# A change to a kernel

A Trainium2 kernel in Tile. Each change is traced through the code before it is run; then its result is given, and at the end why.

## The inputs

From the reference program:

~~~python
D_MODEL = 1024
BATCH = 1
SEQ = 512
DEPTH = 1
GRID_W = 64
CTX_LEN = 256
N_HEADS = 8
HEAD_DIM = 128
D_GDN = N_HEADS * HEAD_DIM
CONV_K = 5
GDN_CHUNK = 64
SGU_GROUPS = 8
SGU_GROUP_DIM = 128
D_SGU = SGU_GROUPS * SGU_GROUP_DIM
SGU_CHUNK = 128
ROWS_PER_CHUNK = SGU_CHUNK // GRID_W
N_EXPERT_GROUPS = 4
EXPERTS_PER_GROUP = 8
N_EXPERTS = N_EXPERT_GROUPS * EXPERTS_PER_GROUP
TOP_K = 2
D_EXPERT = 256
N_MOD = 6
EPS = 1e-6
COL_BETA = 3 * D_GDN
COL_A = COL_BETA + 2 * N_HEADS
COL_Z = COL_A + 2 * N_HEADS
COL_U = COL_Z + D_GDN
COL_V = COL_U + D_SGU
COL_GATE = COL_V + D_SGU
D_IN = COL_GATE + 2 * D_MODEL
kernel_name = 'hybrid_gdn_sgu_hmoe_dit_block'
~~~

The reference program's inputs, by name, type and shape:

~~~text
x: float32 [1, 512, 1024]
c: float32 [1, 1024]
ctx: float32 [1, 256, 1024]
c_ctx: float32 [1024]
ada_w: float32 [1, 1024, 6144]
ada_b: float32 [1, 6144]
norm_mix_g: float32 [1, 1024]
w_in: float32 [1, 1024, 8224]
conv_w: float32 [1, 5, 3072]
a_log: float32 [1, 2, 8]
dt_bias: float32 [1, 2, 8]
gdn_norm_g: float32 [1, 128]
sgu_ln_g: float32 [1, 1024]
sgu_ln_b: float32 [1, 1024]
sgu_w: float32 [1, 8, 128, 128]
sgu_b: float32 [1, 8, 128]
w_branch_a: float32 [1, 1024, 1024]
w_branch_b: float32 [1, 1024, 1024]
w_out: float32 [1, 1024, 1024]
norm_ffn_g: float32 [1, 1024]
router_group_w: float32 [1, 1024, 4]
router_group_b: float32 [1, 4]
router_expert_w: float32 [1, 1024, 32]
router_expert_b: float32 [1, 32]
expert_w1: float32 [1, 32, 1024, 256]
expert_w3: float32 [1, 32, 1024, 256]
expert_w2: float32 [1, 32, 256, 1024]
final_norm_g: float32 [1024]
~~~

## The kernel

This version passes the check below. Parts that the changes do not touch are left out, as marked.

~~~python
from contextlib import ExitStack
import numpy as np
import concourse.bass as bass
import concourse.tile as tile
from concourse import bass_utils, mybir
from concourse import bacc as _bacc
from concourse._compat import with_exitstack
F32 = mybir.dt.float32
F32R = mybir.dt.float32r
I32 = mybir.dt.int32
U32 = mybir.dt.uint32
AF = mybir.ActivationFunctionType
ALU = mybir.AluOpType
PSUM = bass.MemoryType.PSUM
DRAM = bass.MemoryType.DRAM
MUL, ADD, SUB = ALU.mult, ALU.add, ALU.subtract
D = 1024
KT = 8
T = 512
TC = 256
H = 8
NP = 4
NCC, NLC = 2, 4
NCH = NCC + NLC
NM, NML = 2 * NCH, 2 * NLC
CAP = 128
NS, NB, NW = 5, 15, 5
NR = 32 - NS
NL = NR - NB
BASE = CAP * (NS + NB)
YROWS = BASE + 64 * NL
EPS = 1e-6
TZ, TU, TV, TG = 24, 32, 40, 48
def bc(ap, axis, n):
    shape = list(ap.shape)
    idx = [slice(None)] * len(shape)
    idx.insert(axis, None)
    shape.insert(axis, n)
    return ap[tuple(idx)].to_broadcast(shape)
class K:
    def __init__(self, ctx, tc, I, O):
        self.ctx, self.tc, self.nc, self.I, self.O = ctx, tc, tc.nc, I, O
        self.q = 0
        self.chain, self.cpos, self.pace_of = [], 0, 4
    def pool(self, name, bufs=1, space=None, es=None):
        kw = {} if space is None else {"space": space}
        return (es or self.ctx).enter_context(self.tc.tile_pool(name=name, bufs=bufs, **kw))
    def mm3(self, ps, wh, wl, xh, xl, kts=KT, first=True, last=True):
        mm = lambda *a, **k: self.pace(self.nc.tensor.matmul(*a, **k))
        for kt in range(kts):
            mm(ps, wh(kt), xh(kt), start=first and kt == 0, stop=False)
            mm(ps, wh(kt), xl(kt), start=False, stop=False)
            mm(ps, wl(kt), xh(kt), start=False, stop=last and kt == kts - 1)
    ER, ER2, EY, HB = 8, 8, 4, 2
    PIECES, XL = ((0, 32), (32, 48), (48, 64), (64, 96), (96, 128)), (3,)
    PACE, LAG, LEAD = (4, 4, 4, 4), 2, (180, 120, 60, 60)
    def after(self, op, first):
        self.tc.add_manual_dep(op.ins, first.ins.name, mybir.DependencyInfo(mybir.DependencyClass.NoSync, mybir.DependencyReason.DATA),
                               reason="order")
    def pace(self, mm):
        g = int(self.cpos // self.pace_of) - self.LAG
        self.cpos += 1
        if 0 <= g < len(self.chain):
            self.tc.add_manual_dep(mm.ins, self.chain[g].name,
                                   mybir.DependencyInfo(mybir.DependencyClass.NoSync, mybir.DependencyReason.DATA),
                                   reason="scan first")
        return mm
    def consts(self):
        nc, I = self.nc, self.I
        c, k = self.c, self.k
        self.ident = c.tile([128, 128], F32, name="ident")
# ... lines 72 to 74 left out
        self.ones = c.tile([128, 128], F32, name="ones")
        nc.gpsimd.memset(self.ones, 1.0)
        self.mup = c.tile([128, 128], F32, name="mup")
        nc.gpsimd.affine_select(out=self.mup, in_=self.ones, compare_op=ALU.is_ge, fill=0.0, base=0,
                                pattern=[[1, 128]], channel_multiplier=-1)
        self.mdn = c.tile([128, 128], F32, name="mdn")
        nc.gpsimd.affine_select(out=self.mdn, in_=self.ones, compare_op=ALU.is_ge, fill=0.0, base=0,
                                pattern=[[-1, 128]], channel_multiplier=1)
        self.eps = c.tile([128, 1], F32, name="eps")
# ... lines 84 to 87 left out
    def ld(self, name, shape, pool, eng):
        t = pool.tile(shape, F32, name=name)
        eng.dma_start(t, self.I[name])
        return t
    def split(self, hi, lo, src, lo_eng=None):
        nc = self.nc
        a = nc.scalar.copy(hi, src)
        b = (lo_eng or nc.vector).tensor_tensor(lo, src, hi.bitcast(F32), op=SUB)
        return a, b
    def ada_piece(self, r, kt, k, ps, pool, tag, bufs):
        nc = self.nc
        w = pool.tile([128, 2, 512], F32, tag=tag, bufs=bufs, name="adaw")
        (nc.gpsimd if r == 0 and k == 0 else nc.sync).dma_start(w, self.I["adaw"][r, kt, k])
        for g in range(2 * k, 2 * k + 2):
            nc.tensor.matmul(ps[32 * g:32 * g + 32], self.cc_s[:, kt, :], w[:, g % 2, :],
                             start=kt == 0, stop=kt == KT - 1, tile_position=(0, 32 * g))
    def ada_end(self, r, ps, pool):
        nc = self.nc
        sb = pool.tile([128, 512], F32, tag="stage", bufs=2, name="ada_sb")
        self.ada_op = nc.scalar.copy(sb, ps)
        pt = self.ps.tile([128, 4, 128], F32, tag="wx", bufs=2, name="ada_pt")
# ... lines 109 to 111 left out
        m = self.c.tile([128, nr, 16], F32, name=f"mod{r}")
# ... lines 113 to 117 left out
    def ada_rest(self):
        for r in (1, 2):
            ps = self.psc.tile([128, 512], F32, tag="wc", name="ada_ps")
            for kt in range(KT):
                for k in range(2):
                    self.ada_piece(r, kt, k, ps, self.wp, "raw", 3)
                    if kt == KT - 1 and k == 1:
                        self.mods[r] = self.ada_end(r, ps, self.wp)
                    yield
    def rms_rows(self, xt, n, pool, pfx):
        nc = self.nc
        ps = self.ps.tile([128, 512], F32, tag="ms", bufs=2, name=pfx + "ss")
        acc = pool.tile([128, n], F32, name=pfx + "sum")
        for kt in range(KT):
            sq = acc if kt == 0 else pool.tile([128, n], F32, tag=pfx + "sq", bufs=3, name=pfx + "sq")
# ... lines 133 to 136 left out
        r = pool.tile([128, n], F32, tag=pfx + "rstd", name=pfx + "rstd")
# ... lines 138 to 140 left out
    def modulate(self, kt, xt, sc, sh, hi, lo, n, pool, pfx, dve, lo_eng):
        nc = self.nc
        h = pool.tile([128, n], F32, tag=pfx + "mh", bufs=2, name=pfx + "mh")
        if dve:
            nc.vector.tensor_scalar(h, xt[:, kt, :], sc[:, kt:kt + 1], sh[:, kt:kt + 1], op0=MUL, op1=ADD)
        else:
            nc.scalar.activation(h, xt[:, kt, :], AF.Identity, scale=sc[:, kt:kt + 1], bias=sh[:, kt:kt + 1])
        return self.split(hi[:, kt, :], lo[:, kt, :], h, lo_eng)
    def start(self):
        nc, I, c = self.nc, self.I, self.c
        es = ExitStack()
        sp = self.pool("start", es=es)
        xt = sp.tile([128, KT, T], F32, name="xt")
        ct = sp.tile([128, KT, TC], F32, name="ct")
# ... lines 155 to 158 left out
        self.cc_s = c.tile([128, KT, 32], F32, name="cc_s")
        nc.scalar.activation(self.cc_s, self.cc, AF.Silu)
        ps = self.ps.tile([128, 512], F32, tag="wx", bufs=2, name="ada_ps0")
# ... lines 162 to 176 left out
        for k in range(2):
            s = c.tile([128, KT], F32, name=f"sc{k}")
# ... lines 179 to 187 left out
    def wtile(self, src, n=128):
        nc = self.nc
        t = lambda tag, dt, bufs: self.wp.tile([128, KT, 128], dt, tag=tag, bufs=bufs, name=tag)[:, :, :n]
        raw, wh, wl = t("raw", F32, 3), t("wh", F32R, 2), t("wl", F32R, 2)
        nc.sync.dma_start(raw, src)
        self.q += 1
        ops = self.split(wh, wl, raw, nc.gpsimd if self.q % 3 == 0 else nc.vector)
        if self.q <= 2:
            for op, first in zip(ops, self.first[self.q - 1]):
                self.after(op, first)
        return (lambda kt: wh[:, kt, :]), (lambda kt: wl[:, kt, :])
    def proj_x(self, w, ps, hi=None, lo=None):
        hi = self.xhi if hi is None else hi
        lo = self.xlo if lo is None else lo
        self.mm3(ps, w[0], w[1], lambda kt: hi[:, kt, :], lambda kt: lo[:, kt, :])
    def proj_c(self, w, ps):
        self.mm3(ps, w[0], w[1], lambda kt: self.chi[:, kt, :], lambda kt: self.clo[:, kt, :])
    def gates(self):
        nc, c = self.nc, self.c
        es = ExitStack()
        gp = self.pool("gates", es=es)
        w = self.wtile(self.I["wba"], 48)
        px = self.ps.tile([128, 512], F32, tag="wx", bufs=2, name="ba_x")
        pc = self.psc.tile([128, 256], F32, tag="wc", name="ba_c")
        self.proj_c(w, pc[0:48])
        self.proj_x(w, px[0:48])
        raw = gp.tile([48, TC + T], F32, name="ba_raw")
        nc.scalar.copy(raw[:, :TC], pc[0:48])
        nc.scalar.copy(raw[:, TC:], px[0:48])
        pt = self.ps.tile([128, NCH, 32], F32, tag="ms", bufs=2, name="ba_t")
# ... lines 218 to 221 left out
        a = gp.tile([128, 8, NCH, 2], F32, name="a")
        nc.vector.tensor_tensor(by_n(a), cols(0), bc(self.dtb, 1, NCH), op=ADD)
        beta = c.tile([128, 8, NCH, 2], F32, name="beta")
        nc.scalar.activation(by_n(beta), cols(1), AF.Sigmoid)
        self.beta = beta
        W = NCH * 16
        fl = lambda t: t.rearrange("p x n h -> p (x n h)")
        ab = gp.tile([128, W], F32, name="ab")
        nc.scalar.activation(ab, fl(a), AF.Abs)
        e = gp.tile([128, W], F32, name="e")
        nc.scalar.activation(e, ab, AF.Exp, scale=-1.0)
        z = gp.tile([128, W], F32, name="z")
# ... lines 234 to 236 left out
        z2 = gp.tile([128, W], F32, name="z2")
        nc.vector.tensor_tensor(z2, z, z, op=MUL)
        q = gp.tile([128, W], F32, name="qp")
# ... lines 240 to 244 left out
        sp = gp.tile([128, 8, NCH, 2], F32, name="sp")
        nc.vector.scalar_tensor_tensor(fl(sp), q, 2.0, ab, op0=MUL, op1=ADD)
        na = c.tile([128, 8, 2], F32, name="na")
        nc.scalar.activation(na, self.alog, AF.Exp)
        nc.vector.tensor_scalar(na, na, -1.0, None, op0=MUL)
        g = gp.tile([128, 8, NCH, 2], F32, name="g")
        nc.vector.tensor_tensor(g, sp, bc(na, 2, NCH), op=MUL)
        M = NP * NM
        gg = g.rearrange("p x n h -> p (x n h)")
        pg = self.ps.tile([128, 2, M], F32, tag="ms", bufs=2, name="pg")
        pl = self.ps.tile([128, 2 * M], F32, tag="ms", bufs=2, name="pl")
# ... lines 256 to 258 left out
        tile = lambda pool, name: pool.tile([128, 2, NP, NM], F32, name=name)
# ... lines 260 to 267 left out
        dl = gp.tile([128, 2, M], F32, name="dl")
# ... lines 269 to 274 left out
        self.rowsd = self.dp.tile([2, 2, M, 128], F32, name="rowsd")
        for i, t in enumerate((Gf, flat(eG))):
            pr = self.ps.tile([M, 2, 128], F32, tag="ms", bufs=2, name="pr")
            for k in range(2):
                nc.tensor.transpose(pr[:, k, :], t[:, k], self.ident)
            rs = gp.tile([M, 2, 128], F32, tag="rs", bufs=2, name="rs")
# ... lines 281 to 283 left out
    def rows(self, i, k, q, m0):
        return bc(self.rowsd[i, k, NM * q + m0:NM * q + NM].rearrange("m t -> (m t)"), 0, 128)
    def conv(self, ps, n, ct, out, eng=None):
        nc = self.nc
        eng = eng or nc.vector
        acc = self.cp.tile([128, 512], F32, tag="acc", bufs=2, name="acc")
        w = lambda d: self.convw[:, ct, d:d + 1]
        nc.scalar.activation(acc[:, :n], ps[:, :n], AF.Copy, scale=w(2))
        for d in (0, 1, 3, 4):
            o = d - 2
            lo, hi = max(0, -o), n - max(0, o)
            eng.scalar_tensor_tensor(acc[:, lo:hi], ps[:, lo + o:hi + o], w(d), acc[:, lo:hi], op0=MUL, op1=ADD)
        nc.scalar.activation(out, acc[:, :n].rearrange("p (n t) -> p n t", t=128), AF.Silu)
    def pair_front(self, q):
        nc, P, O, F = self.nc, self.hq[q % 2], self.hp, self.fp
        kT = P.tile([128, NM, 128], F32, tag="kT", name="kT")
        vt = P.tile([128, NM, 128], F32, tag="vt", name="vt")
        qT = F.tile([128, NML, 128], F32, tag="qT", name="qT")
        by_head = lambda t: t.rearrange("p (n h) t -> p n h t", h=2)
        gr = F.tile([128, 2, NM, 128], F32, tag="gr", name="gr")
# ... lines 304 to 307 left out
        E = gr[:, 1]
        nc.vector.tensor_tensor(E, gr[:, 0], gr[:, 1], op=ALU.min)
        nc.scalar.activation(E, E, AF.Exp)
        for kind, base in (("k", 8), ("v", 16), ("q", 0)):
            t = by_head({"k": kT, "q": qT, "v": vt}[kind])
            for h in range(2):
                ct = base + 2 * q + h
                w = self.wtile(self.I["win"][ct])
                if kind != "q":
                    pc = self.psc.tile([128, 256], F32, tag="wc", name="pc")
                    self.proj_c(w, pc)
                px = self.ps.tile([128, 512], F32, tag="wx", bufs=2, name="px")
# ... lines 320 to 328 left out
            if kind == "v":
                for g in range(0, NM, 4):
                    pt = self.ps.tile([128, 4, 128], F32, tag="ms", bufs=2, name="ptv")
# ... lines 332 to 335 left out
        ktok = O.tile([128, NM, 128], F32, tag="ktok", name="ktok")
        for g in range(0, NM, 4):
            pt = self.ps.tile([128, 4, 128], F32, tag="ms", bufs=2, name="pt")
# ... lines 339 to 341 left out
        qd = O.tile([128, 2, NML, 128], F32, tag="qd", name="qd")
# ... lines 343 to 345 left out
        sq = O.tile([128, 2, NML, 128], F32, tag="S", name="sq")
        nc.scalar.activation(sq[:, 0], qT, AF.Square)
        ps = self.ps.tile([128, NML], F32, tag="ms", bufs=2, name="pss")
        for j in range(NML):
            nc.tensor.matmul(ps[:, j:j + 1], sq[:, 0, j, :], self.ones[:, 0:1], start=True, stop=True)
        cq = P.tile([128, NML], F32, tag="cq", name="cq")
        nc.vector.tensor_scalar(cq, ps, EPS, 128.0 * EPS, op0=ADD, op1=MUL)
        S = O.tile([128, 2, NML, 128], F32, tag="S", name="S")
        for g in range(0, NML, 4):
            pq = self.ps.tile([128, 4, 128], F32, tag="ms", bufs=2, name="pq")
# ... lines 356 to 361 left out
    def k_side(self, P, q, kT, gr, E):
        nc = self.nc
        ss = P.tile([128, NM], F32, tag="ssk", name="ssk")
        for g in range(0, NM, 4):
            pt = self.ps.tile([128, 4, 128], F32, tag="ms", bufs=2, name="pks")
# ... lines 367 to 370 left out
        n1 = P.tile([128, NM], F32, tag="n1", name="n1")
# ... lines 372 to 374 left out
        cf = P.tile([128, 3, 2, NM], F32, tag="cf", name="cf")
# ... lines 376 to 380 left out
        L = gr[:, 0]
# ... lines 382 to 384 left out
        for g in range(0, NM, 4):
            pk = self.ps.tile([128, 4, 128], F32, tag="ms", bufs=2, name="pk")
# ... lines 387 to 391 left out
    def subst(self, L):
        nc = self.nc
        ld = self.dp.tile([128, NM, 128], F32, tag="Ld", bufs=2, name="Ld")
        nc.sync.dma_start(ld, L)
        X = self.xp.tile([112, 32, 32], F32, tag="X", name="X")
        XT = self.xp.tile([112, 32, 32], F32, tag="XT", name="XT")
# ... lines 398 to 408 left out
        for j in range(1, 31):
            m = 31 - j
            tmp = self.xp.tile([112, 384], F32, tag="xtmp", bufs=1, name="xtmp")
# ... lines 412 to 415 left out
        XT = self.xp.tile([112, 32, 32], F32, tag="XT", name="XT2")
        nc.scalar.copy(XT, X.rearrange("p r c -> p c r"))
        td = self.dp.tile([2, 112, 32, 32], F32, tag="Td", bufs=2, name="Td")
# ... lines 419 to 421 left out
    def inverse(self, q, L, td):
        nc = self.nc
        U = self.Tm[q % 2]
        A = self.xp.tile([128, NM, 32], F32, tag="A", name="A")
        AT = self.xp.tile([128, NM, 64], F32, tag="XT", name="AT")
# ... lines 427 to 441 left out
        pq = self.ps.tile([128, NM, 32], F32, tag="ms", bufs=2, name="pqt")
# ... lines 443 to 448 left out
        Q = self.xp.tile([128, NM, 32], F32, tag="xtmp", bufs=1, name="Q")
        nc.scalar.copy(Q, pq)
        pu = self.ps.tile([128, NM, 32], F32, tag="ms", bufs=2, name="pun")
# ... lines 452 to 457 left out
        put = self.ps.tile([128, NM, 32], F32, tag="ms", bufs=2, name="put")
# ... lines 459 to 470 left out
        Q = self.xp.tile([128, NM, 64], F32, tag="X", name="Q64")
        for n0, nn in ((0, 8), (8, 4)):
            pq = self.ps.tile([128, 8, 64], F32, tag="ms", bufs=2, name="pqh")
# ... lines 474 to 479 left out
        for n0, nn in ((0, 8), (8, 4)):
            pu = self.ps.tile([128, 8, 64], F32, tag="ms", bufs=2, name="puh")
# ... lines 482 to 490 left out
    def scan_step(self, c, step, d):
# ... lines 492 to 500 left out
        pc = self.psc.tile([128, 2, 2, 128], F32, tag=f"ch{d}", bufs=1, name="pch")
        pk, pv = pc[:, 0], pc[:, 1]
        if st is None:
            R = c["vtok"][:, ms[0]:ms[1] + 1]
        else:
            if not last:
                dec = P.tile([128, 2, 128], F32, tag=f"dec{d}", name="dec")
# ... lines 508 to 511 left out
            R = P.tile([128, 2, 128], F32, tag=f"R{d}", name="R")
# ... lines 513 to 518 left out
        if not last:
            vd = P.tile([128, 2, 128], F32, tag=f"vd{d}", name="vd")
# ... lines 521 to 525 left out
            ns = P.tile([128, 2, 128], F32, tag=f"st{d}", bufs=2, name="ns")
# ... lines 527 to 530 left out
        if lat:
            j = n - NCC
            vn = P.tile([128, 2, 128], F32, tag=f"vn{d}", name="vn")
            for h, m in enumerate(ms):
                nc.scalar.activation(vn[:, h], pv[:, h], AF.Copy, scale=c["cf"][:, 0, d, m:m + 1])
            if d == 0:
                c["po"], c["end"] = self.psc.tile([128, 2, 2, 128], F32, tag="po", name="po"), None
# ... lines 538 to 551 left out
    def pair_scans(self, c):
        c["o"] = self.hp.tile([128, NML, 128], F32, tag="o", name="o")
        self.chain, self.cpos, self.pace_of = [], -self.LEAD[c["q"]], self.PACE[c["q"]]
        for step in range(NCH):
            for ab in zip(*(self.scan_step(c, step, d) for d in range(2))):
                self.chain += ab
        self.pair_out(c)
    def pair_out(self, c):
        nc, P, q = self.nc, self.hp, c["q"]
        o = c["o"]
        zs = P.tile([128, NLC, 2, 128], F32, tag="S", name="zs")
        for h in range(2):
            nc.sync.dma_start(zs[:, :, h, :], self.zd[q][:, h].rearrange("p (n t) -> p n t", t=128))
        r = P.tile([128, NML], F32, tag="orr", name="orr")
        for g in range(2):
            sq = self.psc.tile([128, 4, 128], F32, tag="po", name="osq")
# ... lines 568 to 575 left out
        for g in range(2):
            pt = self.psc.tile([128, 4, 128], F32, tag="po", name="pyt")
# ... lines 578 to 581 left out
        d = self.dp.tile([128, 2, T], F32, name=f"yd{q}")
# ... lines 583 to 585 left out
    def fill(self, n=1):
        for _ in range(n):
            if self.fills:
                self.fills.pop(0)()
    def col_tile(self, tile_i, dst, func, scale=1.0):
        nc = self.nc
        w = self.wtile(self.I["win"][tile_i])
        px = self.ps.tile([128, 512], F32, tag="wx", bufs=2, name="pcol")
        self.proj_x(w, px)
        t = self.wp.tile([128, 512], F32, tag="stage", bufs=2, name="stage")
# ... lines 596 to 602 left out
    def col_z(self, q, h):
        if q not in self.zd:
            self.zd[q] = self.dp.tile([128, 2, T], F32, name=f"zd{q}")
        self.col_tile(TZ + 2 * q + h, self.zd[q][:, h], AF.Silu)
    def col_gate(self, j):
        self.col_tile(TG + j, self.gd[j], AF.Tanh, 0.5)
    def sgu(self, bp, mp):
        nc, I = self.nc, self.I
        hi = bp.tile([128, 8, T], F32R, name="bhi")
        lo = bp.tile([128, 8, T], F32R, name="blo")
        v = mp.tile([128, 8, 4, 128], F32, name="v")
        wsT = mp.tile([128, 8, 128], F32, name="wsT")
        nc.scalar.dma_start(wsT, I["wst"])
        t2 = mp.tile([128, 8, 128], F32, name="t2")
        nc.scalar.dma_start(t2, bc(I["bs"], 0, 128))
        lng = mp.tile([128, 8], F32, name="lng")
        nc.scalar.dma_start(lng, I["lng"])
        lnb = mp.tile([128, 8], F32, name="lnb")
        nc.scalar.dma_start(lnb, I["lnb"])
        ada = self.ada_rest()
        st = mp.tile([128, 4, 8, 6], F32, name="bst")
        for j in range(8):
            next(ada), next(ada)
            t = self.col_tile(TV + j, None, AF.Gelu_apprx_tanh)
            pt = self.ps.tile([128, 4, 128], F32, tag="wx", bufs=2, name="pvt")
# ... lines 628 to 632 left out
        for g in range(2):
            pr = self.ps.tile([128, 4, 128], F32, tag="ms", bufs=2, name="prs")
# ... lines 635 to 638 left out
        mv = mp.tile([128, 4, 2], F32, name="mv")
        for n in range(4):
            nc.vector.bn_aggr(mv[:, n, :], st[:, n])
        rs = mp.tile([128, 4], F32, name="mrs")
# ... lines 643 to 646 left out
        for g in range(8):
            next(ada), next(ada)
            u = self.col_tile(TU + g, None, AF.Gelu_apprx_tanh)
            pm = self.ps.tile([128, 4, 128], F32, tag="ms", bufs=2, name="pmx")
            for n in range(4):
                nc.tensor.matmul(pm[:, n, :], v[:, g, n, :], wsT[:, g, :], start=True, stop=True)
            t = mp.tile([128, 512], F32, tag="mx", bufs=1, name="mx")
# ... lines 654 to 658 left out
    def load_split(self, srcs, pool):
        nc = self.nc
        hi = pool.tile([128, 8, T], F32R, name="bhi")
        lo = pool.tile([128, 8, T], F32R, name="blo")
        for k, src in enumerate(srcs):
            y = pool.tile([128, T], F32, tag="yl", bufs=2, name="yl")
            nc.scalar.dma_start(y, src)
            self.split(hi[:, k], lo[:, k], y)
        return hi, lo
    def branch(self, j, gate, wsrc, hi, lo, pool):
        nc = self.nc
        sg = pool.tile([128, 512], F32, tag="gv", bufs=2, name="sg")
        nc.sync.dma_start(sg, self.gd[gate])
        w = self.wtile(wsrc)
        pb = self.ps.tile([128, 512], F32, tag="wx", bufs=2, name="pbr")
        self.proj_x(w, pb, hi, lo)
        nc.vector.scalar_tensor_tensor(sg, sg, 1.0, pb, op0=ADD, op1=MUL)
        return sg
    def col_row(self, name, col, pool, rpool=None):
        nc = self.nc
        pt = self.ps.tile([8, 128], F32, tag="ms", bufs=2, name="pcr")
        nc.tensor.transpose(pt, col, self.ident)
        sb = pool.tile([8, 128], F32, tag="crs", bufs=2, name="crs")
        nc.scalar.copy(sb, pt)
        d = self.dp.tile([8, 128], F32, name=name + "d")
        nc.sync.dma_start(d, sb)
        row = (rpool or pool).tile([128, D], F32, name=name)
        nc.sync.dma_start(row, bc(d.rearrange("k p -> (k p)"), 0, 128))
        return row
    def load_wo(self, pool):
        nc = self.nc
        self.wo = []
        for kt in range(KT):
            raw = self.wp.tile([128, D], F32, tag="raw", bufs=3, name="woraw")
            nc.sync.dma_start(raw, self.I["wo"][128 * kt:128 * kt + 128])
            wh = pool.tile([128, D], F32R, name=f"woh{kt}")
            wl = pool.tile([128, D], F32R, name=f"wol{kt}")
            self.split(wh, wl, raw, nc.gpsimd if kt % 3 == 0 else nc.vector)
            self.wo.append((wh, wl))
    def tail_rows(self, pool):
        nc, I = self.nc, self.I
        hm = pool.tile([128, 8], F32, name="hm")
# ... lines 701 to 703 left out
        sc = pool.tile([128, 8], F32, name="sc4")
        nc.vector.scalar_tensor_tensor(sc, self.mods[2][:, 0, 0:8], 1.0, self.gffn, op0=ADD, op1=MUL)
        self.m4 = self.col_row("m4r", sc, pool)
        wr = pool.tile([128, KT, 36], F32, name="wr")
        nc.scalar.dma_start(wr, I["wr"])
        br = pool.tile([128, 36], F32, name="br")
        nc.scalar.dma_start(br, bc(I["br"], 0, 128))
        w3 = pool.tile([128, KT, 36], F32, name="w3")
        nc.gpsimd.tensor_tensor(w3, wr, bc(self.mods[1][:, 0, 8:16], 2, 36), op=MUL)
        nc.gpsimd.tensor_tensor(wr, wr, bc(sc, 2, 36), op=MUL)
        pl = self.ps.tile([128, 36], F32, tag="ms", bufs=2, name="plc")
# ... lines 715 to 718 left out
    def tail_mix(self, RM, R3):
        nc, I, c = self.nc, self.I, self.c
        es = ExitStack()
# ... lines 722 to 726 left out
        lg = self.ep.tile([128, 4, 36], F32, name="lg")
        self.route_tiles()
        h2d = self.dp.tile([T, D], F32, name="h2d")
        def load(n):
            x = op.tile([128, D], F32, tag="x1", bufs=3, name="x1")
            nc.sync.dma_start(x, I["x"][128 * n:128 * n + 128])
            return x
        xs = [load(n) for n in range(3)]
        self.load_parts(self.ER)
        for n in range(4):
            x1 = xs[n] if n < 3 else load(n)
            for h in range(2):
                po = (psq if n % 2 else self.ps).tile([128, 512], F32, tag="wx", bufs=2, name="pwo")
# ... lines 740 to 746 left out
            xT = op.tile([128, KT, 128], F32, tag="xT", bufs=1, name="xT")
            for g in range(2):
                pt = self.ps.tile([128, 4, 128], F32, tag="ms", bufs=2, name="pht")
# ... lines 750 to 756 left out
            pl = self.ps.tile([128, 36], F32, tag="ms", bufs=2, name="plg")
            for kt in range(KT):
                nc.tensor.matmul(pl, xT[:, kt, :], wr[:, kt, :], start=kt == 0, stop=kt == KT - 1)
            ss = op.tile([128, 2], F32, tag="ss2", bufs=2, name="ss2")
            sq = psq.tile([128, D], F32, tag="sq", bufs=1, name="sqx")
# ... lines 762 to 774 left out
        self.xst = self.xs.tile([128, KT, 2 * T + 64], F32, name="xst")
        R3.close()
        nc.gpsimd.memset(self.xst[:, :, 2 * T:], 0.0)
        self.load_parts(self.ER + self.ER2 - 4)
        self.route(lg)
    def route_tiles(self):
        nc, ep = self.nc, self.ep
        self.iot = lambda t, pat, base=0: nc.gpsimd.iota(t, pattern=pat, base=base, channel_multiplier=0,
                                                         allow_small_or_imprecise_dtypes=True)
        self.w8 = ep.tile([128, 8], F32, name="w8")
        self.iot(self.w8, [[-1, 8]], 8)
        self.we = ep.tile([128, 32], F32, name="we")
        self.iot(self.we, [[-1, 32]], 40)
        self.thr = ep.tile([128, 9], F32, name="thr")
        self.iot(self.thr, [[128, 9]])
        self.thrr = ep.tile([128, NR], F32, name="thrr")
        self.iot(self.thrr, [[1, NR]])
        self.ids = ep.tile([128, NR], F32, name="ids")
        self.iot(self.ids, [[1, NR]], NS)
        self.row = ep.tile([128, 128], F32, name="row")
        self.iot(self.row, [[1, 128]])
    def first_max(self, p, w, tag, out=None):
        nc, rp = self.nc, self.ep
        n = p.shape[-1]
        mx = rp.tile([128, 4], F32, name=tag + "m")
        nc.vector.tensor_reduce(mx, p, axis=mybir.AxisListType.X, op=ALU.max)
        eq = rp.tile([128, 4, n], F32, name=tag + "e")
        nc.vector.tensor_tensor(eq, p, bc(mx, 2, n), op=ALU.is_equal)
        nc.vector.tensor_tensor(eq, eq, bc(w, 1, 4), op=MUL)
        if out is None:
            out = rp.tile([128, 4], F32, name=tag + "i")
        nc.vector.tensor_reduce(out, eq, axis=mybir.AxisListType.X, op=ALU.max)
        return mx, out, eq
    def route(self, lg):
        nc, c = self.nc, self.c
        es = ExitStack()
# ... lines 811 to 813 left out
        X = mybir.AxisListType.X
        BF = mybir.dt.bfloat16
# ... lines 816 to 820 left out
        t4 = ap.tile([128, 4, 4, 8], F32, name="t4")
        nc.vector.tensor_tensor(t4, le, bc(geq, 3, 8), op=MUL)
        li = ap.tile([128, 4, 8], F32, name="li")
        nc.vector.tensor_reduce(li, t4.rearrange("p n g e -> p n e g"), axis=X, op=ADD)
        ei = ap.tile([128, 2, 4], F32, name="ei")
# ... lines 826 to 828 left out
        l2, _, _ = self.first_max(li, w8, "b", ei[:, 1])
        nc.vector.scalar_tensor_tensor(ei, bc(gi, 1, 2), 8.0, ei, op0=MUL, op1=ADD)
        e8 = ei.rearrange("p k n -> p (k n)")
        OH = ap.tile([128, 8, 32], BF, name="OH")
        nc.vector.tensor_tensor(OH, bc(we, 1, 8), bc(e8, 2, 32), op=ALU.is_equal)
        LT = ap.tile([128, 8, 32], BF, name="LT")
        nc.vector.tensor_tensor(LT, bc(e8, 2, 32), bc(we, 1, 8), op=ALU.is_gt)
        pr = self.ps.tile([128, 4, 32], F32, tag="ms", bufs=2, name="prk")
# ... lines 837 to 841 left out
        slot = rp.tile([128, 2, 4, 32], F32, name="slot")
        nc.vector.tensor_tensor(slot, OH.rearrange("p (k n) e -> p k n e", k=2), bc(pr, 1, 2), op=MUL)
        pos = rp.tile([128, 2, 4], F32, name="pos")
        nc.vector.tensor_reduce(pos, slot, axis=X, op=ADD)
        pc = self.ps.tile([128, 2, 32], F32, tag="ms", bufs=2, name="pct")
# ... lines 847 to 852 left out
        ge = rp.tile([128, 8, 9], F32, name="ge")
        nc.vector.tensor_tensor(ge, bc(p8, 2, 9), bc(thr, 1, 8), op=ALU.is_ge)
        r8 = rp.tile([128, 8], F32, name="r8")
        nc.vector.tensor_reduce(r8, ge[:, :, 1:8], axis=X, op=ADD)
        nc.vector.scalar_tensor_tensor(r8, r8, -128.0, p8, op0=MUL, op1=ADD)
        ohr = rp.tile([128, 8, 128], BF, name="ohr")
        for i in range(0, 8, 4):
            nc.vector.tensor_tensor(ohr[:, i:i + 4], bc(row, 1, 4), bc(r8[:, i:i + 4], 2, 128), op=ALU.is_equal)
        ohj = rp.tile([128, 8, 8], F32, name="ohj")
        nc.gpsimd.tensor_tensor(ohj, ge[:, :, 0:8], ge[:, :, 1:9], op=SUB)
        jt = rp.tile([128, 2, 8, 8], BF, name="jt")
        for o in range(2):
            nc.gpsimd.tensor_tensor(jt[:, o], ohj, bc(self.tokn[:, o], 2, 8), op=MUL)
        ptk = self.ps.tile([128, 2, 8], F32, tag="ms", bufs=2, name="ptk")
        for i in range(8):
            nc.tensor.matmul(ptk, ohr[:, i, :], jt[:, :, i, :], start=i == 0, stop=i == 7)
        tkf = rp.tile([128, 8], F32, name="tkf")
# ... lines 870 to 872 left out
        win = rp.tile([128, 32], F32, name="win")
        self.after(nc.vector.tensor_scalar(win, self.off, 2.0 * T - 64, None, op0=ALU.min), self.last)
        nc.vector.tensor_copy(self.offi, win[0:1])
        eg = rp.tile([128, 4, 4], F32, name="eg")
        self.after(nc.vector.tensor_tensor(eg, gl, bc(gm, 2, 4), op=SUB), self.last)
        nc.scalar.activation(eg, eg, AF.Exp)
        pg = rp.tile([128, 4], F32, name="pg_")
        nc.vector.tensor_reduce(pg, eg, axis=X, op=ADD)
        e2 = rp.tile([128, 4], F32, name="e2")
        self.after(nc.vector.tensor_tensor(e2, l2, l1, op=SUB), self.last)
# ... lines 883 to 886 left out
        kk = rp.tile([128, NR], F32, name="kk")
        self.after(nc.vector.scalar_tensor_tensor(kk, self.count[:, NS:], 32.0, we[:, NS:], op0=MUL, op1=ADD), self.last)
        rel = rp.tile([128, NR, NR], BF, name="rel")
        nc.vector.tensor_tensor(rel, bc(kk, 1, NR), bc(kk, 2, NR), op=ALU.is_gt)
        rank = rp.tile([128, NR], F32, name="rank")
        nc.vector.tensor_reduce(rank, rel, axis=X, op=ADD)
        nc.vector.tensor_tensor(rel[0:1], bc(self.thrr[0:1], 2, NR), bc(rank[0:1], 1, NR), op=ALU.is_equal)
        trr = rp.tile([1, NR, NR], F32, name="trr")
        def by_rank(i, t):
            nc.vector.tensor_tensor(trr, rel[0:1], bc(t, 1, NR), op=MUL)
            by = rp.tile([1, NR], F32, tag="by", name="by")
            nc.vector.tensor_reduce(by, trr, axis=X, op=ADD)
            nc.vector.tensor_copy(self.byi[i], by)
        by_rank(0, self.ids[0:1])
        for j in range(8):
            if j % 2 == 0:
                two = self.eraw_tile("xg", True).rearrange("p (k d) -> p k d", k=2)
            xg = two[:, j % 2]
            gather = nc.gpsimd.indirect_dma_start(out=xg, out_offset=None, in_=self.h2d,
                                                  in_offset=bass.IndirectOffsetOnAxis(ap=tki[:, j:j + 1], axis=0))
            pt = self.psm.tile([128, 8, 128], F32, tag="p2", bufs=2, name="pxt")
            for k in range(KT):
                nc.tensor.transpose(pt[:, k, :], xg[:, 128 * k:128 * k + 128], self.ident)
            nc.scalar.copy(self.xst[:, 0:4, 128 * j:128 * j + 128], pt[:, 0:4])
            nc.vector.tensor_copy(self.xst[:, 4:8, 128 * j:128 * j + 128], pt[:, 4:8])
        end = rp.tile([1, 32], F32, name="end")
# ... lines 913 to 915 left out
        mx = rp.tile([1, NS - 1], F32, name="mxe")
        nc.vector.tensor_tensor(mx, end[:, 0:NS - 1], end[:, 1:NS], op=ALU.max)
        nc.vector.tensor_copy(self.mxi[:, 0:NS - 1], mx)
        by_rank(1, win[0:1, NS:])
        by_rank(2, end[:, NS:])
        de = rp.tile([128, 32], F32, name="de")
        iot(de, [[CAP, 32]])
        ce = rp.tile([128, 32], F32, name="ce")
        nc.vector.tensor_scalar(ce[:, NS:], rank, float(NB), None, op0=ALU.min)
        nc.vector.tensor_tensor(ce[:, NS:], ce[:, NS:], rank, op=ADD)
        nc.vector.tensor_scalar(de[:, NS:], ce[:, NS:], 64.0, float(CAP * NS), op0=MUL, op1=ADD)
        nc.vector.tensor_scalar(ce, de, float(CAP), None, op0=ADD)
        self.after(nc.gpsimd.tensor_tensor(de, de, win, op=SUB), gather)
        dl = rp.tile([128, 2, 8], F32, name="dl")
# ... lines 930 to 933 left out
        yrow = rp.tile([128, 8], F32, name="yrow")
        nc.vector.tensor_tensor(yrow, p8, dl[:, 0], op=ADD)
        past = rp.tile([128, 8], F32, name="past")
# ... lines 937 to 942 left out
    def moe_setup(self):
        nc, c = self.nc, self.c
        BF = mybir.dt.bfloat16
        self.onesb = c.tile([128, 128], BF, name="onesb")
        nc.gpsimd.memset(self.onesb, 1.0)
        self.lt = c.tile([128, 128], BF, name="lt")
        nc.gpsimd.affine_select(out=self.lt, in_=self.onesb, compare_op=ALU.is_gt, fill=0.0, base=0,
                                pattern=[[1, 128]], channel_multiplier=-1)
        self.tokn = c.tile([128, 2, 8], F32, name="tokn")
        for o, (pat, m) in enumerate((([[0, 8]], 1), ([[0, 2], [128, 4]], 0))):
            nc.gpsimd.iota(self.tokn[:, o], pattern=pat, base=0, channel_multiplier=m, allow_small_or_imprecise_dtypes=True)
        self.gate = c.tile([128, 2, 4], F32, name="gate")
        self.count = c.tile([128, 32], F32, name="count")
        self.off = c.tile([128, 32], F32, name="off")
        self.offi = c.tile([1, 32], I32, name="offi")
        self.cnti = c.tile([1, 32], I32, name="cnti")
        self.mxi = c.tile([1, NS - 1], I32, name="mxi")
        self.byi = [c.tile([1, NR], I32, name=f"byi{i}") for i in range(3)]
        self.posi = c.tile([128, 8], I32, name="posi")
        self.tki = c.tile([128, 8], I32, name="tki")
        self.ysort = self.dp.tile([YROWS + 2 * T, D], F32, name="ysort")
    def define_rows(self):
        nc = self.nc
        v = self.ysort[:BASE].rearrange("(e s r) d -> s r e d", s=4, r=32)
        u = self.ysort[BASE:YROWS].rearrange("(e s r) d -> s r e d", s=2, r=32)
        w = self.ysort[YROWS:].rearrange("(e r) d -> e r d", r=128)
        src = self.I["wo"][0:128]
        src4 = src.rearrange("(r e) d -> r e d", e=4)
        return [lambda b=b, e=e: nc.sync.dma_start(v[b, :, e:min(e + 4, NS + NB)], src4[:, :min(4, NS + NB - e)]) for b in range(1, 4) for e in range(0, NS + NB, 4)] + \
            [lambda e=e: nc.sync.dma_start(u[1, :, e:min(e + 4, NL)], src4[:, :min(4, NL - e)]) for e in range(0, NL, 4)] + \
            [lambda e=e: nc.sync.dma_start(w[e], src) for e in range(2 * T // 128)]
    def eraw_tile(self, name, second=None):
        if second is None:
            i, self.nraw = self.nraw, self.nraw + 1
            second = self.er2 and (i < self.ER + self.ER2 or i % (self.ER + self.ER2) >= self.ER) and i >= self.ER
        if second:
            return self.er2.tile([128, 2048], F32, tag="eraw2", bufs=self.ER2, name=name)
        return self.er.tile([128, 2048], F32, tag="eraw", bufs=self.ER, name=name)
    def units(self):
        big = [(NS + r,) for r in range(NW)]
        small = [(NS + r, NS + r + 1) for r in range(NW, NR, 2)]
        self.U = [(0,)] + [(e, e + 1) for e in range(1, NS, 2)]
        while big or small:
            self.U += big[:1] + small[:2]
            big, small = big[1:], small[2:]
        ins = lambda u: [(e, k) for e in self.U[u] for k in range(2)]
        outs = lambda u: [(e, 2) for e in self.U[u]]
        self.LOADS = ins(0)
        for u in range(1, len(self.U)):
            self.LOADS += ins(u) + outs(u - 1)
        self.LOADS += outs(len(self.U) - 1)
        self.LOADS.sort(key=lambda p: p[0] >= NS)
    def load_parts(self, n):
        nc = self.nc
        while self.loaded < min(n, 96):
            e, k = self.LOADS[self.loaded]
            r = self.eraw_tile("eraw")
            if e < NS:
                nc.sync.dma_start(r, self.I["we"][e, k])
            else:
                if e not in self.eid:
                    self.eid[e] = nc.values_load(self.byi[0][0:1, e - NS:e - NS + 1], engines=(mybir.EngineType.SP,),
                                                 min_val=NS, max_val=31, skip_runtime_bounds_check_because="an expert")
                nc.sync.dma_start(r, self.I["we"][bass.ds(self.eid[e], 1), k].rearrange("o p f -> (o p) f"))
            self.eraw[e, k] = r
            self.loaded += 1
    def window(self, es, past=0):
        nc = self.nc
        n = 128 // len(es)
        xw = self.eh.tile([128, KT, 128], F32, tag="exw", bufs=2, name="exw")
        for i, e in enumerate(es):
            src = self.offi[0:1, e:e + 1] if e < NS else self.byi[1][0:1, e - NS:e - NS + 1]
            o = nc.values_load(src, engines=(mybir.EngineType.DVE,), min_val=0, max_val=2 * T - 64,
                               skip_runtime_bounds_check_because="the windows lie inside the tile")
            nc.vector.tensor_copy(xw[:, :, n * i:n * i + n], self.xst[:, :, bass.ds(o + past, n)])
        return xw
    def unit_in(self, es, w, xw):
        nc, ew = self.nc, self.ew
        n = 128 // len(es)
        p13 = self.ps.tile([128, 512], F32, tag="wx", bufs=2, name="p13")
        for kt in range(KT):
            for i in range(len(es)):
                r = slice(n * i, n * i + n)
                kw = {} if n == 128 else dict(tile_position=(0, n * i))
                nc.tensor.matmul(p13[r], xw[:, kt, r], w[i][kt // 4][:, kt % 4, :], start=kt == 0, stop=kt == KT - 1, **kw)
        hid = ew.tile([128, 256], F32, tag="hid", bufs=1, name="hid")
        nc.scalar.activation(hid, p13[:, 0:256], AF.Silu)
        nc.vector.tensor_tensor(hid, hid, p13[:, 256:512], op=MUL)
        pt = self.ps.tile([128, 2, 128], F32, tag="ms", bufs=2, name="pht2")
        for j in range(2):
            nc.tensor.transpose(pt[:, j, :], hid[:, 128 * j:128 * j + 128], self.ident)
        hT = ew.tile([128, 2, 128], F32, tag="hT", bufs=self.HB, name="hT")
        nc.vector.tensor_copy(hT, pt)
        return hT
    def rows_of(self, e):
        return self.nc.values_load(self.cnti[0:1, e:e + 1] if e < NS else self.byi[2][0:1, e - NS:e - NS + 1],
                                   engines=(mybir.EngineType.Pool,), min_val=0, max_val=2 * T,
                                   skip_runtime_bounds_check_because="an expert has at most T tokens")
    def unit_out(self, es, w2, hT, past=0):
        nc, ew = self.nc, self.ew
        n = 128 // len(es)
        p2 = self.psm.tile([128, 2, 512], F32, tag="p2", bufs=2, name="p2")
        for h in range(2):
            for kt in range(2):
                for i in range(len(es)):
                    r = slice(n * i, n * i + n)
                    kw = {} if n == 128 else dict(tile_position=(0, n * i))
                    nc.tensor.matmul(p2[r, h, :], hT[:, kt, r], w2[i][:, kt, 512 * h:512 * h + 512],
                                     start=kt == 0, stop=kt == 1, **kw)
        y = ew.tile([128, D], F32, tag="ey", bufs=self.EY, name="ey")
        nc.vector.tensor_tensor(y, p2.rearrange("p a b -> p (a b)"), self.m5, op=MUL)
        for i, e in enumerate(es):
            m = self.rows_of(e)
            row = CAP * e if e < NS + NB else BASE + 64 * (e - NS - NB)
            for a, b in self.PIECES:
                if past <= a < past + n:
                    kw = dict(cond=m > a) if a else {}
                    nc.gpsimd.dma_start(self.ysort[row + a:row + b], y[n * i + a - past:n * i + b - past], **kw)
    def second(self, es, w, w2):
        src = self.mxi[0:1, es[0]:es[0] + 1] if es[0] < NS else self.byi[2][0:1, es[0] - NS:es[0] - NS + 1]
        m = self.nc.values_load(src, min_val=0, max_val=2 * T, skip_runtime_bounds_check_because="an expert has at most T tokens")
        with self.tc.If(m > 64):
            self.unit_out(es, w2, self.unit_in(es, w, self.window(es, 64)), 64)
    def experts(self):
        done, cur, xw = 0, None, self.xst[:, :, 0:128]
        for u in range(len(self.U) + 1):
            self.load_parts(done + self.ER + self.ER2)
            last, cur = cur, None
            if u < len(self.U):
                es = self.U[u]
                w = [[self.eraw.pop((e, k)).rearrange("p (k c) -> p k c", k=4) for k in range(2)] for e in es]
                cur = es, w, self.unit_in(es, w, xw)
                if u + 1 < len(self.U):
                    xw = self.window(self.U[u + 1])
                done += 2 if len(es) == 1 else 0
            if last:
                es, w, hT = last
                w2 = [self.eraw.pop((e, 2)).rearrange("p (k c) -> p k c", k=2) for e in es]
                self.unit_out(es, w2, hT)
                done += 1 if len(es) == 1 else 6
                if len(es) == 2 and es[0] < NS + NB:
                    self.second(es, w, w2)
    def overflow(self):
        nc, tc, ew = self.nc, self.tc, self.ew
        mx = ew.tile([1, 1], I32, name="mx")
        nc.vector.tensor_reduce(mx, self.count[0:1, :], axis=mybir.AxisListType.X, op=ALU.max)
        v = nc.values_load(mx, min_val=0, max_val=T, skip_runtime_bounds_check_because="an expert has at most T tokens")
        with tc.If(v > 128):
            pidx = ew.tile([128, 1], F32, name="pidx")
            nc.gpsimd.iota(pidx, pattern=[[0, 1]], base=0, channel_multiplier=1, allow_small_or_imprecise_dtypes=True)
            dst = ew.tile([128, 3, 32], I32, name="dst")
            tkd = self.dp.tile([2 * T + 3 * 128 + 128, 1], I32, name="tkd")
            zt = ew.tile([128, 4], I32, name="zt")
            nc.vector.memset(zt, 0)
            nc.sync.dma_start(tkd[2 * T:].rearrange("(j p) o -> p (j o)", p=128), zt)
            nc.sync.dma_start(tkd[:2 * T].rearrange("(j p) o -> p (j o)", p=128), self.tki)
            for w in range(3):
                a = ew.tile([128, 32], F32, tag="ova", name="ova")
                nc.vector.tensor_scalar(a, self.count, pidx, -128.0 * (w + 1), op0=SUB, op1=ADD)
                nc.vector.tensor_scalar(a, a, 0.0, 1048576.0, op0=ALU.is_le, op1=MUL)
                nc.vector.tensor_tensor(a, a, self.off, op=ADD)
                nc.vector.tensor_scalar(a, a, pidx, 128.0 * (w + 1) + YROWS, op0=ADD, op1=ADD)
                nc.vector.tensor_copy(dst[:, w, :], a)
            cnt = ew.tile([1, 32], I32, name="cnt")
            nc.vector.tensor_copy(cnt, self.count[0:1, :])
            with tc.For_i(0, 32, 1) as e:
                v = nc.values_load(cnt[0:1, bass.ds(e, 1)], min_val=0, max_val=T,
                                   skip_runtime_bounds_check_because="an expert has at most T tokens")
                for w in range(3):
                    with tc.If(v > 128 * (w + 1)):
                        self.expert_dyn(e, w, dst, tkd)
    def expert_dyn(self, e, w, dst, tkd):
        nc, ew = self.nc, self.ew
        ET = mybir.EngineType
        o = nc.values_load(self.offi[0:1, bass.ds(e, 1)], engines=(ET.SP,), min_val=0, max_val=2 * T,
                           skip_runtime_bounds_check_because="a count of the 2 T assignments")
        di = ew.tile([128, 1], I32, tag="di", name="di")
        nc.vector.tensor_copy(di, dst[:, w, bass.ds(e, 1)])
        si = ew.tile([128, 1], I32, tag="dsi", name="dsi")
# ... lines 1122 to 1127 left out
        xg = ew.tile([128, D], F32, tag="ey", bufs=self.EY, name="dxg")
# ... lines 1129 to 1131 left out
        xT, hT = buf[:, 0:KT], buf[:, KT:KT + 2]
        for k in range(KT):
            pt = self.ps.tile([128, 128], F32, tag="ms", bufs=2, name="dpt")
            nc.tensor.transpose(pt, xg[:, 128 * k:128 * k + 128], self.ident)
            nc.vector.tensor_copy(xT[:, k, :], pt)
        p13 = self.ps.tile([128, 512], F32, tag="wx", bufs=2, name="dp13")
# ... lines 1138 to 1140 left out
        hid = ew.tile([128, 256], F32, tag="hid", bufs=1, name="dhid")
        nc.scalar.activation(hid, p13[:, 0:256], AF.Silu)
        nc.vector.tensor_tensor(hid, hid, p13[:, 256:512], op=MUL)
        for k in range(2):
            pt = self.ps.tile([128, 128], F32, tag="ms", bufs=2, name="dpt2")
            nc.tensor.transpose(pt, hid[:, 128 * k:128 * k + 128], self.ident)
            nc.vector.tensor_copy(hT[:, k, :], pt)
        y = ew.tile([128, D], F32, tag="ey", bufs=self.EY, name="dy")
        for h in range(2):
            p2 = self.ps.tile([128, 512], F32, tag="wx", bufs=2, name="dp2")
# ... lines 1151 to 1156 left out
    def combine_load(self):
        nc, I = self.nc, self.I
        row = self.xst.rearrange("p k t -> p (k t)")
        self.xs4 = [row[:, D * n:D * n + D] for n in range(4)]
        self.gr = row[:, 4 * D:5 * D]
        self.res_load([n for n in range(5) if n not in self.XL])
    def res_load(self, ns, first=None):
        for n in ns:
            i = self.nc.sync.dma_start(*((self.xs4[n], self.x1d[128 * n:128 * n + 128]) if n < 4 else (self.gr, bc(self.I["fg"], 0, 128))))
            if first:
                self.after(i, first)
    def combine(self):
        nc, ew = self.nc, self.ew
        gr, xs = self.gr, self.xs4
        for n in range(4):
# ... lines 1172 to 1180 left out
            ss = ew.tile([128, 2], F32, tag="fss", bufs=2, name="fss")
# ... lines 1182 to 1192 left out
    def run(self):
# ... lines 1194 to 1204 left out
        self.xhi = self.hx.tile([128, KT, T], F32R, name="xhi")
        self.xlo = self.hx.tile([128, KT, T], F32R, name="xlo")
        with right():
            hc = self.pool("hc", es=R1)
        self.chi = hc.tile([128, KT, TC], F32R, name="chi")
        self.clo = hc.tile([128, KT, TC], F32R, name="clo")
# ... lines 1211 to 1222 left out
        self.Tm = [self.hq[k].tile([128, 2, NM, 128], F32, name=f"Tm{k}") for k in range(2)]
# ... lines 1224 to 1226 left out
        self.gd = self.dp.tile([16, 128, T], F32, name="gd")
# ... lines 1228 to 1239 left out
        es = ExitStack()
# ... lines 1241 to 1244 left out
        md = self.dp.tile([8, 128, T], F32, name="md")
# ... lines 1246 to 1251 left out
        RM = ExitStack()
# ... lines 1253 to 1255 left out
        self.mhi = rm.tile([128, 8, T], F32R, name="mhi")
        self.mlo = rm.tile([128, 8, T], F32R, name="mlo")
# ... lines 1258 to 1260 left out
        for j in range(8):
            t = self.branch(j, j, self.I["wa"][j], yhi, ylo, yp)
            b = yp.tile([128, T], F32, tag="mb", bufs=2, name="mb")
# ... lines 1264 to 1270 left out
        self.x1d = self.dp.tile([T, D], F32, name="x1d")
        self.er = self.pool("er")
        self.eraw, self.parts, self.hids, self.loaded = {}, {}, {}, 0
# ... lines 1274 to 1276 left out
        self.ew = self.pool("ew")
# ... lines 1278 to 1281 left out
def pack(x, c, ctx, c_ctx, ada_w, ada_b, norm_mix_g, w_in, conv_w, a_log, dt_bias, gdn_norm_g,
# ... lines 1283 to 1285 left out
    A = lambda t: np.ascontiguousarray(np.asarray(t))
    cm = lambda t: A(np.asarray(t).T.reshape(KT, 128, -1).transpose(1, 0, 2))
    col = lambda v: A(np.asarray(v).reshape(-1, 128).T)
    tiles = lambda w: A(np.asarray(w).reshape(KT, 128, -1, 128).transpose(2, 1, 0, 3))
    w = np.asarray(w_in)[0]
    I = {}
# ... lines 1292 to 1324 left out
    w2 = np.asarray(expert_w2)[0].reshape(32, 2, 128, D).transpose(0, 2, 1, 3).reshape(32, 1, 128, 2048)
# ... lines 1326 to 1328 left out
def tile_block(ctx: ExitStack, tc: tile.TileContext, I, O):
    K(ctx, tc, I, O).run()
def kernel(**inputs):
    arrays = pack(**inputs)
    nc = _bacc.Bacc("TRN2", target_bir_lowering=False, num_devices=1)
    I = {k: nc.dram_tensor(k, v.shape, F32, kind="ExternalInput").ap() for k, v in arrays.items()}
    out = nc.dram_tensor("out", (T, D), F32, kind="ExternalOutput").ap()
    with tile.TileContext(nc, schedule_with_timeline_sim=True) as tc:
        tile_block(tc, I, {"out": out})
    r = bass_utils.run_bass_kernel_spmd(nc, [arrays], core_ids=[0])
    return np.asarray(r.results[0]["out"]).reshape(1, T, D)
~~~

## The check

Each version is built for the chip and then run in the instruction-level simulator with its race detector on. The run must end, and the outputs must be finite and agree with the reference within bounds. A version can fail by a data race, a semaphore race, a deadlock, NaN or inf, wrong values, a read of memory that it has not written, or a refusal by the build. The simulator fills memory that was never written with NaN and refuses most reads of bytes that still belong to an earlier tile. Tile gives a tile its slot at its first write; tiles of one tag take their slots in the order in which the code first writes them, while other ready work may be reordered; a deadlock over slots is found when the kernel is built.

## Change 1, to the kernel above

~~~diff
--- before.py
+++ after.py
@@ -775,7 +775,7 @@
         self.xst = self.xs.tile([128, KT, 2 * T + 64], F32, name="xst")
         R3.close()
         nc.gpsimd.memset(self.xst[:, :, 2 * T:], 0.0)
-        self.load_parts(self.ER + self.ER2 - 4)
+        self.load_parts(13)
         self.route(lg)
     def route_tiles(self):
         nc, ep = self.nc, self.ep
@@ -898,10 +898,9 @@
             nc.vector.tensor_reduce(by, trr, axis=X, op=ADD)
             nc.vector.tensor_copy(self.byi[i], by)
         by_rank(0, self.ids[0:1])
+        two = [self.eraw_tile("xg", True).rearrange("p (k d) -> p k d", k=2) for _ in range(2)]
         for j in range(8):
-            if j % 2 == 0:
-                two = self.eraw_tile("xg", True).rearrange("p (k d) -> p k d", k=2)
-            xg = two[:, j % 2]
+            xg = two[j // 2 % 2][:, j % 2]
             gather = nc.gpsimd.indirect_dma_start(out=xg, out_offset=None, in_=self.h2d,
                                                   in_offset=bass.IndirectOffsetOnAxis(ap=tki[:, j:j + 1], axis=0))
             pt = self.psm.tile([128, 8, 128], F32, tag="p2", bufs=2, name="pxt")
@@ -991,7 +990,6 @@
         for u in range(1, len(self.U)):
             self.LOADS += ins(u) + outs(u - 1)
         self.LOADS += outs(len(self.U) - 1)
-        self.LOADS.sort(key=lambda p: p[0] >= NS)
     def load_parts(self, n):
         nc = self.nc
         while self.loaded < min(n, 96):
@@ -1058,9 +1056,10 @@
                 if past <= a < past + n:
                     kw = dict(cond=m > a) if a else {}
                     nc.gpsimd.dma_start(self.ysort[row + a:row + b], y[n * i + a - past:n * i + b - past], **kw)
-    def second(self, es, w, w2):
+    def second(self, es, w):
         src = self.mxi[0:1, es[0]:es[0] + 1] if es[0] < NS else self.byi[2][0:1, es[0] - NS:es[0] - NS + 1]
         m = self.nc.values_load(src, min_val=0, max_val=2 * T, skip_runtime_bounds_check_because="an expert has at most T tokens")
+        w2 = [self.eraw[e, 2].rearrange("p (k c) -> p k c", k=2) for e in es]
         with self.tc.If(m > 64):
             self.unit_out(es, w2, self.unit_in(es, w, self.window(es, 64)), 64)
     def experts(self):
@@ -1074,14 +1073,14 @@
                 cur = es, w, self.unit_in(es, w, xw)
                 if u + 1 < len(self.U):
                     xw = self.window(self.U[u + 1])
-                done += 2 if len(es) == 1 else 0
+                if len(es) == 2 and es[0] < NS + NB:
+                    self.second(es, w)
+                done += 2 * len(es)
             if last:
                 es, w, hT = last
                 w2 = [self.eraw.pop((e, 2)).rearrange("p (k c) -> p k c", k=2) for e in es]
                 self.unit_out(es, w2, hT)
-                done += 1 if len(es) == 1 else 6
-                if len(es) == 2 and es[0] < NS + NB:
-                    self.second(es, w, w2)
+                done += len(es)
     def overflow(self):
         nc, tc, ew = self.nc, self.tc, self.ew
         mx = ew.tile([1, 1], I32, name="mx")
~~~

### Trace

1. The hunks in order.
   - tail_mix: `self.load_parts(self.ER + self.ER2 - 4)` (12) becomes `load_parts(13)`. It touches pool `er2`, tag `eraw2`.
   - route: four `xg` tiles, one made per even j, become two made in front and indexed by `two[j // 2 % 2]`. Tag `eraw2`.
   - units: the sort of `LOADS` goes, so the parts come in unit order.
   - second: the parameter `w2` goes; the parts are read by `self.eraw[e, 2]`, without a pop.
   - experts: `second` moves from behind `unit_out` of the previous unit to behind `unit_in` of the current one. `done` now grows by `2 * len(es)` and `len(es)`. Tags touched: `exw`, `hid`, `hT`, `ey`, `wx`, `ms`, `p2`.

2. The load order. NS=5, NB=15, NW=5, NR=27. U = (0), (1,2), (3,4), (5), (10,11), (12,13), (6), (14,15), and so on. LOADS by index:
   - 0-1: ins of 0.
   - 2-5: ins of 1,2; 6: (0,2).
   - 7-10: ins of 3,4; 11-12: (1,2),(2,2).
   - 13-14: (5,0),(5,1); 15-16: (3,2),(4,2).
   - 17-20: ins of 10,11; 21: (5,2).
   - 22-25: ins of 12,13; 26-27: outs of 10,11.

   Question: does `load_parts(13)` reach an expert with e >= NS, whose id comes from `self.byi[0]`, before route has written it? Indices 0 to 12 hold only experts 0 to 4. The first that needs byi[0] is index 13, and the printed calls load it only from experts(), after `by_rank(0, self.ids[0:1])`. Closed.

3. The gather slots. `eraw_tile` sends i=0..7 to `eraw`, 8..15 to `eraw2`, 16..23 to `eraw`, and so on. Loads 8..12 hold 5 of the 8 `eraw2` slots, and the two xg tiles make 7. Load 13 takes the eighth; 14 and 15 take slots that xg leaves after its last transposes, which come earlier in the code. Within route, j=0,1 use two[0], j=2,3 two[1], j=4,5 two[0] again, j=6,7 two[1]. The rewrite at j=4 follows the transposes of j=0 on the same tile, an access-history dependency that Tile tracks. first writes come in order two[0], two[1]. Closed. `gather` still names the last DMA for `self.after`.

4. Is each part loaded before it is used, and does `done` match a prefix of LOADS?
   - u=0: load to 16; uses 0,1; done=2.
   - u=1: load to 18; ins 2-5; second needs indices 11,12, both present; done=6; unit_out(0) pops 6; done=7.
   - u=2: load to 23; ins 7-10; second needs 15,16, present; done=11, then 11,12 popped, done=13.
   - u=3: load to 29; ins 13,14; done=15, then 15,16, done=17.
   - u=4: load to 33; ins 17-20; second needs 26,27, present; done=21, then 21, done=22.
   - u=5: load to 38; second needs outs at 30,31, present.
   - Late units: min(n, 96) caps the loads, and the last unit has loaded everything.

   The used parts are always a prefix, and any 16 consecutive indices put 8 in each pool. No KeyError and no slot cycle over the weights. At the end, u=len(U) only runs unit_out. Closed.

5. Output rows. `second` writes pieces 64-96 and 96-128 by `past <= a < past + n` with past=64; unit_out later writes pieces below 64. Rows are disjoint within CAP=128, so the swapped order of the two cannot overwrite a result. The test `es[0] < NS + NB` admits (18,19) last, whose rows are CAP wide. Closed.

6. `exw`, bufs=2. At u, window(u) is done with after unit_in(u), window(u+1) is live, and the window inside the If takes the other slot. Two suffice. `hid`, bufs=1: each is finished within its own unit_in. `p13`, `pht2` and `p2` also finish within their calls. `ey` has 4 slots, and its readers are the ysort DMAs already issued. Closed.

7. `hT`, bufs=`self.HB`, and the class line says `ER, ER2, EY, HB = 8, 8, 4, 2`. Question: how many hT tiles live at once?
   - Before: at u, unit_in(u) wrote hT(u); unit_out(u-1) read hT(u-1) for the last time; then second(u-1) wrote its own hT. Two at most.
   - After, at u=1: hT(0) was written at u=0 and is read by `self.unit_out(es, w2, hT)` under `if last:`, later in this iteration. `self.unit_in(es, w, xw)` writes hT(1), read only at u=2. Then `self.second(es, w)` runs, whose If holds `self.unit_in(es, w, self.window(es, 64))` and so writes a third `hT`.

   Both slots are held: one by hT(0), whose last reader is unit_out(0), after the If in the code; the other by hT(1), whose last reader comes an iteration later.

8. Can the scheduler bring unit_out(0) in front? Ready work outside conditionals may be reordered, and unit_out(0) needs nothing from the If. But a Tile If schedules its contents as one discrete unit, and outside instructions cannot be interleaved with those inside. Once the If has begun, the write of the third hT waits for a slot whose release lies behind the If, while the If cannot end without that write. This happens at trace time whatever m is, since both branches are built. Only if the whole If were held back behind the matmuls of unit_out(0) would a slot be free; no printed line orders it so. The same recurs at u=2, u=4, u=5 and every pair unit with es[0] < 20.

9. Other items. The shared reads of `self.eraw[e, 2]` by second and unit_out are both reads. Operands and engines in moved code are unchanged. `values_load` for eid keeps its relative order, since the former sort was stable among e >= NS. The left-out parts of route, tail_mix and run do not bear on the hT count.

10. Weighing. The load reordering, the xg sharing and the `done` arithmetic all hold. The moved `second` needs three hT tiles with two slots, and the release it needs is on the far side of the conditional. The likely first result is a slot deadlock found when the kernel is built; the remaining doubt is whether the builder may place the whole If behind unit_out of the previous unit.

Verdict before the run: it deadlocks (chance of passing: 15 in 100).

### Result

The version deadlocked.

~~~text
DeadlockException: Deadlock detected!
Tile eraw_8279 (needed by I-8280, InstDMACopy from kernel.py::1004) is waiting for a slot of tag 'eraw' (without tag= or offset=, a tile's tag is its name) of pool 'er' (bufs=8); all of that tag's slots are held by eraw_7423, eraw_7425, eraw_7427, eraw_7429, eraw_7431, eraw_7433, eraw_8160, eraw_8162.
Tile hT_8241 (needed by I-8208, BassTileConditionalBlock from kernel.py::1063) is waiting for a slot of tag 'hT' (without tag= or offset=, a tile's tag is its name) of pool 'ew' (bufs=2); all of that tag's slots are held by hT_8149, hT_8190.
If the tiles on a line above must be live at the same time, raise bufs= for their tag or give some of them another tag.
  line 1335, in kernel: with tile.TileContext(nc, schedule_with_timeline_sim=True) as tc:
~~~

## Trying a fix

Steps 7 and 8 found it: `hT_8241`, needed by the conditional at line 1063, is the third `hT`; `hT_8149` and `hT_8190` hold both slots. `eraw_8279` is a load queued behind the same If. A repair must release the previous `hT` first; moving `second` costs no space.

~~~diff
--- before.py
+++ after.py
@@ -1074,6 +1074,4 @@
                 if u + 1 < len(self.U):
                     xw = self.window(self.U[u + 1])
-                if len(es) == 2 and es[0] < NS + NB:
-                    self.second(es, w)
                 done += 2 * len(es)
             if last:
@@ -1082,4 +1080,6 @@
                 self.unit_out(es, w2, hT)
                 done += len(es)
+            if cur and len(cur[0]) == 2 and cur[0][0] < NS + NB:
+                self.second(cur[0], cur[1])
     def overflow(self):
         nc, tc, ew = self.nc, self.tc, self.ew
~~~

With `second` behind the previous unit's `unit_out`, only the current `hT` stays live, so two slots suffice. It still runs before its own unit's `unit_out`, and `cur` keeps the right experts and weights. Its parts are loaded, and the next `load_parts` reuses only parts whose readers come earlier in the code. No tile is added. The remaining risk is a fault in the load order or the gathers that the deadlock hid; it looks small. Chance of passing: 88 in 100.

The patched version passed the check.

The run confirms that two `hT` slots suffice with `second` behind the previous unit's `unit_out`; the patched version was not run on a chip. The patch cures the fault and gives up only the If's place ahead of that `unit_out`. "A repair must release the previous `hT` first" is false: a third slot, by `HB`, would also lift the wait, if pool `ew` has room.

## Why change 1 failed

The deciding rule is stated with the check: tiles of one tag are first written in code order. unit_out(0) first writes its `p2` and `ey` tiles after those of the If, so it cannot run ahead and free hT(0).

Before the change unit_out(u-1) came first, so only hT(u) and the If's own were live when `second` ran.

On a chip. The build stops while the instructions are being ordered, so no program exists and nothing reaches a chip.

The trace in hindsight. Step 7 decided it: hT(0), hT(1) and the If's own tile against two slots.

Step 8 is false in four places. "unit_out(0) needs nothing from the If": tag order puts its `p2` and `ey` behind those of the If. "Once the If has begun": the message shows the block itself waiting for the slot, so it never begins. "both branches are built": `with self.tc.If(m > 64):` has no Else. "This happens at trace time": the message points at the `with tile.TileContext` line, on whose exit the traced instructions are scheduled.

The doubt left in step 10, whether the If may be placed behind unit_out(0), is settled: with the code in that order, it was not. The counts in steps 2, 4 and 6 recount correctly, and the patched version keeps the load order and the `done` sums at each `load_parts` call.

To carry over. When a conditional that makes its own tiles is moved ahead of the last reader of an earlier tile of the same tag, count the live tiles against bufs. Then check whether that reader's other tags also order it behind the conditional.
